# A change to a kernel

A Trainium2 kernel in raw Bass. Each change is traced through the code before it is run; then its result is given, and at the end why.

## The inputs

From the reference program:

~~~python
D_MODEL = 1024
BATCH = 1
SEQ = 256
DEPTH = 1
DEC_BATCH = 8
DEC_SEQ = 1
PAST_LEN = 1024
PAGE_SIZE = 128
HEAD_DIM = 64
A_HEADS = 8
A_WIDTH = A_HEADS * HEAD_DIM
A_DECAY_RANK = 64
A_ICLR_RANK = 64
A_GATE_RANK = 128
A_GN_EPS = 64e-5
B_HEADS = 8
B_KV_HEADS = 2
B_GROUP = B_HEADS // B_KV_HEADS
B_WIDTH = B_HEADS * HEAD_DIM
KV_WIDTH = B_KV_HEADS * HEAD_DIM
CMP_BLOCK = 32
CMP_HIDDEN = 128
SEL_BLOCK = 64
SEL_RATIO = SEL_BLOCK // CMP_BLOCK
TOP_N = 16
WINDOW = 512
Q_BLOCK = 128
FORCE_SCORE = 1e4
N_BUCKETS = 32
MAX_EXACT = N_BUCKETS // 2
MAX_DISTANCE = 1024
N_EXPERTS = 32
TOP_K = 4
D_FF = 1024
SWIGLU_ALPHA = 1.702
SWIGLU_LIMIT = 7.0
MOE_CHUNK = 128
NORM_EPS = 1e-6
NEG_INF = -1e30
A_COLS = (A_WIDTH, A_WIDTH, A_WIDTH, A_DECAY_RANK, A_ICLR_RANK, A_GATE_RANK)
A_PROJ = 3 * A_WIDTH + A_DECAY_RANK + A_ICLR_RANK + A_GATE_RANK
B_PROJ = B_WIDTH + 6 * KV_WIDTH + 3 * B_HEADS
GATE_PROJ = 2 * D_MODEL
MIX_COLS = (A_PROJ, B_PROJ, GATE_PROJ)
~~~

The reference program's inputs, by name, type and shape:

~~~text
x_prompt: float32 [1, 256, 1024]
x_sample: float32 [8, 1, 1024]
cache_cmp_kv: float32 [1, 80, 128, 2, 2, 64]
cache_sel_kv: float32 [1, 80, 128, 2, 2, 64]
state_win_kv: float32 [1, 8, 512, 2, 2, 64]
state_rwkv: float32 [1, 8, 8, 64, 64]
state_rwkv_shift: float32 [1, 8, 1792]
page_table: int32 [8, 8]
norm_attn: float32 [1, 1024]
w_in: float32 [1, 1024, 5144]
mu_shift: float32 [1, 1792]
w0: float32 [1, 512]
w_decay_up: float32 [1, 64, 512]
a0: float32 [1, 512]
w_iclr_up: float32 [1, 64, 512]
w_gate_up: float32 [1, 128, 512]
k_k: float32 [1, 512]
k_a: float32 [1, 512]
r_k: float32 [1, 8, 64]
ln_x_w: float32 [1, 512]
ln_x_b: float32 [1, 512]
pe_cmp_k: float32 [1, 32, 64]
pe_cmp_v: float32 [1, 32, 64]
w_cmp_k1: float32 [1, 2048, 128]
w_cmp_k2: float32 [1, 128, 64]
w_cmp_v1: float32 [1, 2048, 128]
w_cmp_v2: float32 [1, 128, 64]
rel_bias: float32 [32, 8]
w_br_a: float32 [1, 512, 1024]
w_br_b: float32 [1, 512, 1024]
w_out: float32 [1, 1024, 1024]
norm_ffn: float32 [1, 1024]
w_router: float32 [1, 1024, 32]
b_router: float32 [1, 32]
w_up: float32 [1, 32, 1024, 2048]
b_up: float32 [1, 32, 2048]
w_down: float32 [1, 32, 1024, 1024]
b_down: float32 [1, 32, 1024]
norm_final: float32 [1024]
~~~

## The kernel

This version passes the check below. Parts that the changes do not touch are left out, as marked.

~~~python
import math
from contextlib import ExitStack
import numpy as np
import concourse.bass as bass
from concourse import mybir
F32 = mybir.dt.float32
BF16 = mybir.dt.bfloat16
I32 = mybir.dt.int32
U32 = mybir.dt.uint32
ALU = mybir.AluOpType
ACT = mybir.ActivationFunctionType
AX = mybir.AxisListType.X
P = 128
D = 1024
KD = D // P
# ... lines 16 to 18 left out
HD = 64
# ... lines 20 to 78 left out
def build(nc, a, o, scratch):
    ctx = ExitStack()
    with ctx:
# ... lines 82 to 114 left out
        after = P
# ... lines 116 to 139 left out
        ring_in = {2 * i: sem(f"ring_in{i}", True) for i in range(8)}
        def slot_of(k):
            return pairs[k // 2][:, k % 2, :]
        def upper_weights(sp, e, parts):
            for q in parts:
                sp.dma_start(pairs[q][:], a["w_up"][0][e, 256 * q:256 * q + 256, :].rearrange("(p c) n -> p c n", c=2)).then_inc(ring_in[2 * q], 16)
        def lower_weights(sp, e):
            for j in range(2):
                slot = 8 + 4 * e + 2 * j
                sp.dma_start(pairs[slot // 2][:], a["w_down"][0][e, 512 * j:512 * j + 512, :].rearrange("(p b c) n -> p b (c n)", b=2, c=2)).then_inc(ring_in[slot], 16)
# ... lines 150 to 170 left out
        def cmp_piece(pool, p):
            src = a["cache_cmp_kv"][0].rearrange("n (q s r) a g d -> (n q s) (r a g d)", q=4, s=8)
            for t in range(2):
                pool.indirect_dma_start(C["raw"][p][:, t, :], None, src,
                                        bass.IndirectOffsetOnAxis(ap=C["idx"][:, p, t:t + 1], axis=0)).then_inc(C["raw_in"][p], 16)
        def cmp_weights(sp, dst, late, done, paced=False):
            for i, name in enumerate("kv"):
                for g, gs in enumerate(halves_of):
                    if paced and i + g:
                        sp.wait_ge(done, 16 * (2 * i + g))
                    sp.dma_start(dst[gs, i], a[f"w_cmp_{name}1"][0][1024 * late:1024 * late + 1024, :].rearrange("(r d) n -> d r n", d=HD)).then_inc(done, 16)
# ... lines 182 to 188 left out
        def rwkv():
            C["w1"], C["w2"] = sb(front, "w_cmp1", [P, 2, 16, P]), sb(front, "w_cmp2", [P, 2, HD])
            C["idx"] = sb(front, "block_rows", [P, 8, 2], U32)
# ... lines 192 to 195 left out
            late = gT[:].rearrange("p a b -> p (a b)")
            C["raw"] = [z.rearrange("p (t c) -> p t c", t=2) for z in (xf[:, 0:2048], late[:, 0:2048])]
# ... lines 198 to 201 left out
            C["sS"] = late[:, 2048:4096].rearrange("p (i j) -> p i j", j=HD)
# ... lines 203 to 217 left out
        def project(ps, ar, q, wc, av, br, vt, ktt, r, k, v):
            with nc.Block() as block, ExitStack() as st:
# ... lines 220 to 245 left out
                prmT, pv, hTp, hT_ok = sem("prm_turned"), sem("prev_turned"), sem("h_turned"), sem("h_ready")
# ... lines 247 to 322 left out
                def _(act):
# ... lines 324 to 357 left out
                    def lora_out(i):
# ... lines 359 to 363 left out
                        elif i < 8:
# ... lines 365 to 397 left out
                def _(dve):
# ... lines 399 to 483 left out
                    for p in range(8):
                        ts_(C["idx"][:, p, :], pages[:], 32.0, cols8[:, p:p + 1], ALU.mult, ALU.add).then_inc(C["idx_ok"], 1)
# ... lines 486 to 494 left out
                def _(pe):
# ... lines 496 to 581 left out
                    for i, src in enumerate((wsm[:], kk[:, :, TP:T], cum[:, :, TP:T], q["k2"][:, :, TP:T], v[:, :, TP:T], r[:, :, TP:T])):
                        if i < 2:
                            pe.wait_ge(kv_ok, i + 5)
                        elif i < 4:
# ... lines 586 to 604 left out
        def rwkv_chunks(ar, q, bk, wc, av, br, vt, ktt, r, v):
            with nc.Block() as block, ExitStack() as st:
# ... lines 607 to 743 left out
                def _(pe):
# ... lines 745 to 812 left out
                    def added(lo, lh, rh, start, ok):
                        for tt in range(2):
# ... lines 815 to 817 left out
                            if ok is not None:
                                mm.then_inc(ok, 1)
                    pe.wait_ge(bonus_ok, 4)
                    added(6, ktt, vt, True, None)
# ... lines 822 to 827 left out
                    added(4, vt, RK, True, None)
# ... lines 829 to 836 left out
                    added(6, br[:, :, 0, :], wu[:, :, 1, :], False, nd)
                    added(4, wu[:, :, 1, :], br[:, :, 1, :], False, None)
# ... lines 839 to 886 left out
        def compress(sel, rows, qg, hot, B0, B1, gtok, bin_):
            with nc.Block() as block, ExitStack() as st:
# ... lines 889 to 965 left out
                def _(act):
# ... lines 967 to 969 left out
                    for b in range(NR // 2):
# ... lines 971 to 978 left out
                        for i in (i for i, at in enumerate(at_half) if at // 2 == b and i in on_act):
# ... lines 980 to 982 left out
                            elif i == 8:
                                copy(y[:, :, TP:T], banks[3][:, 0:4 * TS].rearrange("p (m t) -> p m t", m=4)).then_inc(set_a, 1)
                            elif i >= 13:
# ... lines 986 to 1000 left out
                def _(dve):
# ... lines 1002 to 1004 left out
                    def sample_half(task):
# ... lines 1006 to 1012 left out
                        elif t == 1:
                            step(nc.vector.reduce_sum(sa[:, hs], tmp, axis=AX))
                            step(tt_(S, S, keys(w_), ALU.mult))
                        elif t == 2:
                            step(tt_(tmp, vals(sa), keys(b_), ALU.mult))
                        elif t == 3:
                            step(tt_(S, S, tmp, ALU.subtract))
                        elif t == 4:
                            step(tt_(tmp, vals(val), keys(k_), ALU.mult))
                        elif t == 5:
                            step(tt_(S, S, tmp, ALU.add), s_parts)
                        elif t == 6:
# ... lines 1025 to 1078 left out
                def _(pe):
# ... lines 1080 to 1089 left out
                    def setup(i):
# ... lines 1091 to 1098 left out
                        elif i < 7:
# ... lines 1100 to 1103 left out
                        elif i == 7:
                            for t, (t0, n) in enumerate(TILES):
                                mm = nc.tensor.transpose(banks[3][0:n, 32 * t:32 * t + 24], tile_of(GT)[0:24, t0:t0 + n], ident[0:24, 0:24])
                        elif i == 8:
# ... lines 1108 to 1110 left out
                        elif i < 13:
# ... lines 1112 to 1370 left out
        def attend_samples(sel, qg, B1, sc_, sel_in, br_in):
            with nc.Block() as block, ExitStack() as st:
# ... lines 1373 to 1378 left out
                parts = spare[:, 1281:1281 + 16 * HD].rearrange("p (a d) -> p a d", d=HD)
# ... lines 1380 to 1398 left out
                sexp, ptd, pte_a, pte_d, pv, y_ok, yt = (
                    sem("s_" + n) for n in ("exp", "p_turned", "pT_act", "pT_dve", "pv", "y_ready", "y_turned"))
# ... lines 1401 to 1440 left out
                def _(dve):
# ... lines 1442 to 1506 left out
                    step(tt_(parts[:, 12:16, :], vnew[:].rearrange("p i (g d) -> p (i g) d", g=2), by_d(coef[:, 3, :]), ALU.mult))
                    dve.wait_ge(pv, 1)
                    for br in range(3):
                        step(tt_(parts[:, 4 * br:4 * br + 4, :], banks[br][:, 0:2 * P].rearrange("p (a d) -> p a d", d=HD), by_d(coef[:, br, :]), ALU.mult))
                    nc.vector.reduce_sum(y[:], parts.rearrange("p a d -> p d a"), axis=AX).then_inc(y_ok, 1)
                @block.tensor
                def _(pe):
# ... lines 1514 to 1529 left out
                    def turn(gi):
                        j, c = groups[gi]
                        for k in range(4):
# ... lines 1533 to 1539 left out
                            elif u - 4 in by_act:
# ... lines 1541 to 1599 left out
        def merge(sel, br_in):
            with nc.Block() as block, ExitStack() as st:
# ... lines 1602 to 1609 left out
                ab, mix_ok, od, oe, twice_ok, wr_ok, sqd, partd, part_a, part_d, x_clear = (sem("mg_" + n) for n in (
                    "ab", "mix_ready", "out", "xT_ready", "twice_ready", "router_scaled", "squares", "parts", "logits_read", "squares_read", "x_cleared"))
# ... lines 1612 to 1683 left out
                    pe.wait_ge(mix_ok, KD - 1)
                    pe.wait_ge(wo_in, 16 * KD)
                    pe.wait_ge(x_again, 48)
                    pe.wait_ge(twice_ok, 1)
                    for m in range(KD):
                        if m >= 2:
                            pe.wait_ge(oe, m - 1)
                        for c in range(KD):
                            if m == 0 and c == KD - 1:
                                pe.wait_ge(mix_ok, KD)
                            mmul(banks[m % 2][:, 0:T], wo(c)[:, P * m:P * m + P], mix[:, c, :], start=(c == 0), stop=False)
                        for t, (t0, n) in enumerate(TILES):
                            mm = mmul(banks[m % 2][:, t0:t0 + n], x[:, t, P * m:P * m + P], twice[:, 0:n], start=False, stop=(t == 2))
                        mm.then_inc(od, 1)
                    pe.wait_ge(wr_ok, 1)
                    for m in range(KD):
                        gs = slice(NEXP * (m % 4), NEXP * (m % 4) + NEXP)
                        pe.wait_ge(oe, m + 1)
                        mm = mmul(banks[2][gs, 0:T], wr[:, m, :], xT[:, m, :], start=(m < 4), stop=(m >= 4))
                    mm.then_inc(partd, 1)
                    for m in range(KD):
                        gs = slice(NEXP * (m % 4), NEXP * (m % 4) + NEXP)
                        pe.wait_ge(sqd, m + 1)
                        mm = mmul(banks[3][gs, 0:T], R["rk"][:, 1, 0:NEXP], sqT[m], start=(m < 4), stop=(m >= 4))
                    mm.then_inc(partd, 1)
                    filled(banks[7], 1)
        B, S = {}, {}
        def expert_buffers():
            front.close()
            sb(moe, "ex_all", [P, (TEMPS - BASE) // 4])
            work = at("ex_work", [P, 8, 512], BASE)
            B["bias"], B["pick"] = bias_rows, bias_picks
            for name, shape, dt, place in (("picks", [3 * NEXP, SLOTS], F32, BASE + 28832), ("kept", [P, 2, D], F32, BASE + 16384),
                                           ("si", [P, 1], U32, BASE + 29344), ("tw", [P, 2], F32, BASE + 29376),
                                           ("own", [P, 3, SLOTS], F32, BASE + 29408), ("place", [P, 3, NEXP], F32, BASE + 30176),
                                           ("x0", [P, 512], F32, SPARE), ("rows2", [TS, D], F32, BASE + 4 * KD * T),
                                           ("iota", [P, 3 * P], F32, SPARE), ("back", [P, 3 * P], F32, SPARE + 1536)):
                B[name] = at("ex_" + name, shape, place, dt)
            B["pick_up"], B["pick_down"] = B["picks"][0:2 * NEXP, :], B["picks"][2 * NEXP:3 * NEXP, :]
            B["low_bias"], B["kept_samples"] = bias_rows[2 * NEXP:3 * NEXP, :], bias_rows[3 * NEXP:3 * NEXP + TS, :]
            for i, name in enumerate(("h", "g", "lin", "sig", "y", "xg")):
                B[name] = work[:, i]
            for i, name in enumerate(("hT", "xT")):
                B[name] = work[:, 6 + i].rearrange("p (a b) -> p a b", a=4)
            for n in ("up_used", "down_used", "x_in", "x_turned", "xT_ready", "up_done", "g_ready", "sig_ready", "h_ready",
                      "h_turned", "hT_ready", "down_done", "y_ready", "tw_read", "back_ready", "comb", "added", "u_read", "idx", "pick_up", "pick_down", "rows_stored", "table_read", "routes_done", "ninth_in",
                      "kept", "own_ready", "picked", "xg_ready"):
                S[n] = sem("ex_" + n)
        def route(st):
            h = [B["kept"][:, 0, :], B["kept"][:, 1, :], B["rows2"]]
            row_banks = [banks[i] for i in (0, 1, 2, 3, 7, 0)]
            xT, lparts, fold = M["xT"], M["part"], M["fold"]
            wr, br, num, rk, dest = (R[z] for z in ("wr", "br", "num", "rk", "dest"))
            ss, top_d = sb(st, "ffn_ss", [P, 3]), sb(st, "top_below", [P, 3, TOPK])
            SMALL = BASE + 4 * KD * T + 4 * D
            lg, asg, rank = (at(n, [P, 3, NEXP], SMALL + 12 * NEXP * i) for i, n in enumerate(("logits", "assigned", "rank")))
            top, topi, topf = sb(st, "top8", [P, 3, 8]), sb(st, "top8_i", [P, 3, 8], U32), sb(st, "top8_f", [P, 3, 8])
            tsum = sb(st, "top_sum", [P, 3])
            cnt, extra = sb(st, "counts", [P, NEXP]), sb(st, "extra", [P, NEXP])
            tmp = sb(st, "route_tmp", [P, NEXP])
            part, slot, ocol, first = (sb(st, "rt_" + n, [P, 3, TOPK]) for n in ("part", "slot", "ocol", "first"))
            cell = at("cells", [P, 3, TOPK, 2, NEXP], SPARE + 3072)
            more_cell = at("more_cells", [P, 3, TOPK, 2, MORE], SPARE + 3072)
            ohr, xeq = at("one_hot_times", [P, 3, TOPK, NEXP], SPARE + 6144), at("extra_hit", [P, 3, TOPK, MORE], SPARE + 7680)
            own = at("first_rows", [P, 3, SLOTS], SPARE + 7680)
            oh = at("one_hot", [P, 3, TOPK, NEXP], SPARE + 8448)
            rki, base = at("rt_rank_k", [P, 3, TOPK], SPARE + 9984), at("extra_base", [P, NEXP], SPARE + 10048)
            hit = xT[:].rearrange("p a b -> p (a b)")[:, 0:3 * TOPK * P].rearrange("p (a b c) -> p a b c", a=3, b=TOPK)
            rows_f, empty = (at(n, [P, NCHUNK], SMALL + 36 * NEXP + 4 * NCHUNK * i) for i, n in enumerate(("rows_f", "rows_empty")))
            ov = sb(st, "over_f", [1, 2 * MORE])
            wl, upto = at("over_w", [1, MORE, NEXP], BASE), sb(st, "over_upto", [1, NEXP])
            warm = sb(st, "table_of_exp", [P, 1])
            ss_ok, more_chain = Signal("ss_cleared"), Signal("rt_more_step")
            ms, root, h_ok, td, te, lgd, rkd = (sem("rt_" + n) for n in (
                "ms", "root", "h_ready", "turned", "x_ready", "logits", "ranks"))
            more_ok, more_tab, more_rows = (sem("rt_more_" + n) for n in ("cells", "table", "rows"))
            own_ok, first_d, first_ok = (sem("rt_first_" + n) for n in ("pick", "summed", "rows"))
            rst_ok, msd, asg_ok, mxr, ex, cell_ok, tab = (sem("rt_" + n) for n in (
                "rms_ready", "mean_squares", "assigned_ready", "below_ready", "exp", "cells_ready", "table"))
            def sp_routes(sp):
                sp.dma_start(ninth[:], a["w_up"][0][1, 0:256, :].rearrange("(p c) n -> p c n", c=2)).then_inc(S["ninth_in"], 16)
            def act_routes(act):
                act.wait_ge(ms, 2)
                nc.scalar.activation(ss[:], ss[:], ACT.Sqrt).then_inc(root, 1)
                nc.scalar.activation(warm[:], ident[:, 0:1], ACT.Exp)
                def own_rows(i):
                    t, n, cols = i // 2, TILES[i // 2][1], slice(512 * (i % 2), 512 * (i % 2) + 512)
                    nc.scalar.activation(x[0:n, t, cols], row_banks[i][0:n, :], ACT.Copy).then_inc(te, 1)
                def rows_out(i):
                    t, n, cols = i // 2, TILES[i // 2][1], slice(512 * (i % 2), 512 * (i % 2) + 512)
                    act.wait_ge(td, i + 1)
# ... lines 1775 to 1778 left out
                    if i % 2:
                        t0 = TILES[t][0]
                        act.wait_ge(h_ok, i + 1)
                        act.dma_start(scratch["h"][t0:t0 + n, :], h[t][0:n, :]).then_inc(S["rows_stored"], 16)
# ... lines 1783 to 1792 left out
            def dve_routes(dve):
# ... lines 1794 to 1827 left out
                nc.vector.tensor_copy(B["pick_up"], B["pick"][0:2 * NEXP, 0:1].to_broadcast([2 * NEXP, SLOTS])).then_inc(S["pick_up"], 1)
                nc.vector.tensor_copy(B["pick_down"], B["pick"][2 * NEXP:3 * NEXP, 0:1].to_broadcast([NEXP, SLOTS])).then_inc(S["pick_down"], 1)
# ... lines 1830 to 1845 left out
                table_rows(step, banks[7], 0, NEXP, S["table_read"])
# ... lines 1847 to 1861 left out
                nc.vector.tensor_copy(over[:], ov[:]).then_inc(S["routes_done"], 1)
                dve.wait_ge(S["routes_done"], 1)
# ... lines 1864 to 1899 left out
            def pool_routes(pool):
                pool.wait_ge(S["rows_stored"], 48)
# ... lines 1902 to 1914 left out
            def pe_routes(pe, upper_bias):
# ... lines 1916 to 1960 left out
                def later_tables():
                    table(1)
                    table(2).then_inc(tab, 1)
                return later_tables
            return sp_routes, pool_routes, act_routes, dve_routes, pe_routes, gains, dve_routes_more, pool_routes_more, pe_routes_more
        def experts():
            with ExitStack() as st:
                expert_tiles(B, S, st, *route(st))
            moe.close()
        def halves(table):
            return table.rearrange("t (c d) -> (t c) d", c=2)
        def expert_tiles(B, S, st, sp_routes, pool_routes, act_routes, dve_routes, pe_routes, gains, dve_routes_more, pool_routes_more, pe_routes_more):
            early_banks = ((2, 7), (2, 4), (0, 2), (0, 3), (1, 5), (1, 6))
            late_banks = ((2, 4), (2, 2), (0, 3), (0, 5), (1, 0), (1, 1))
            LATE = 6
            linear_ok = sem("ex_linear_ready")
            root_in = sb(st, "root_table", [P, 1])
            names = ("w", "x_in", "x_turned", "xT", "up", "g", "lin", "sig", "l", "h", "h_turned", "hT", "down", "y_ready", "comb", "idx", "pick", "tw", "back", "added")
            w_in, x_in, x_turned, xT_ready, up_done, g_ready, lin_ready, sig_ready, l_ok, h_ready, h_turned, hT_ready, \
                down_done, y_ready, comb_ok, idx, pick_ok, tw_read, back_ok, added = (sem("more_" + n) for n in names)
            y = B["y"]
            sums = ((0, 2), (0, 3), (1, 5), (1, 6), (2, 7), (2, 0))
            sq_out, y_out = ([slot_of(k)[:, D * c:D * c + D] for k, c in at_] for at_ in (((12, 0), (12, 1), (13, 0)), ((13, 1), (14, 0), (14, 1))))
            gained = slot_of(15)[0:TS, 0:D]
            ss, eps = sb(st, "final_ss", [P, 2, 3]), sb(st, "final_eps", [P, 1])
            sq, root, z_ok, s_ok, eps_ok = (sem("fin_" + n) for n in ("squares", "roots", "sample_gained", "sample_scale", "eps"))
            y_ok = [sem(f"fin_y_ready{t}") for t in range(3)]
            norm_order = (2, 0, 1)
            def summed(eng, again, i):
                if again:
                    eng.wait_ge(added, 6 * MORE)
                else:
                    eng.wait_ge(S["added"], 6 * (NEXP - 1) + 2 * i + 2)
            def more_of(eng):
                return eng.value_load(over[0:1, 0:1], min_val=0, max_val=MORE)
            def each(eng, tile, count=None, routes_more=None, done=None):
                with eng.If((more_of(eng) if count is None else count) > 0):
                    if routes_more is not None:
                        routes_more(eng)
                    tile(0, eng.value_load(over[0:1, MORE:MORE + 1], min_val=0, max_val=NEXP - 1), True)
                    with eng.Fori(1, MORE) as c:
                        tile(c, eng.value_load(over[0:1, bass.ds(c + MORE, 1)], min_val=0, max_val=NEXP - 1), False)
                    if done is not None:
                        done(eng)
            with nc.Block() as block:
# ... lines 2006 to 2017 stand in the diff
                                         a["w_up"][0][bass.ds(e, 1), 256 * q:256 * q + 256, :].rearrange("e (p c) n -> (e p) c n", c=2)
                                         ).then_inc(ring_in[2 * q], 16)
                    def down(e, half, wait):
                        for j in range(2):
                            slot = 8 + 4 * half + 2 * j
                            if wait and j < 1:
                                sp.wait_ge(S["down_used"], 1 * (e - 2) + j + 1)
                            elif wait:
                                sp.wait_ge(S["down_done"], e - 1)
# ... lines 2027 to 2034 stand in the diff
                    with sp.Fori(2, NEXP // 2) as pair:
                        for half in range(2):
                            up(2 * pair + half, True)
                            down(2 * pair + half, half, True)
                    def further(c, e, first):
                        if not first:
                            sp.wait_ge(down_done, c)
                        for k in range(8):
                            sp.dma_start(slot_of(k), a["w_up"][0][bass.ds(e, 1), P * k:P * k + P, :].rearrange("e p n -> (e p) n")).then_inc(w_in, 16)
                            sp.dma_start(slot_of(8 + k // 2)[:, D * (k % 2):D * (k % 2) + D],
                                         a["w_down"][0][bass.ds(e, 1), P * k:P * k + P, :].rearrange("e p n -> (e p) n")).then_inc(w_in, 16)
                    sp.wait_ge(S["down_done"], NEXP)
                    def normed_again(sp):
                        for t in norm_order:
                            sp.wait_ge(y_ok[t], 2)
                    each(sp, further, None, None, normed_again)
                    for t in norm_order:
                        t0, n = TILES[t]
                        sp.wait_ge(y_ok[t], 1)
                        dst = o["y_p"][0, t0:t0 + n, :] if t < 2 else o["y_s"][:, 0, :]
                        sp.dma_start(dst, y_out[t][0:n]).then_inc(outs.sem, 16)
                        outs.n += 16
                    sp.wait_ge(win_copied, 16)
                    sp.wait_ge(outs.sem, outs.n)
                @block.gpsimd
                def _(pool):
                    step = stepper(pool, pool_chain)
                    last_row = pool.to_reg(2 * T - 1)
                    def gather(e, n, wait):
                        if wait:
                            pool.wait_ge(S["x_in"], 16 * (e - 1))
                        nc.gpsimd.tensor_copy(B["si"][:], src_row[:, bass.ds(e, 1)]).then_inc(S["idx"], 1)
                        pool.wait_ge(S["idx"], n)
                        if wait:
                            pool.wait_ge(S["x_turned"], e)
                        pool.nop(nofuse=True)
                        pool.indirect_dma_start(B["xg"][:], None, halves(scratch["h"]), bass.IndirectOffsetOnAxis(ap=B["si"][:, 0:1], axis=0),
                                                bounds_check=last_row, oob_is_err=False).then_inc(S["x_in"], 16)
                    pool_routes(pool)
                    step(nc.gpsimd.memset(B["xg"][:], 0.0))
                    pool.wait_ge(S["table_read"], 1)
                    gather(1, 1, False)
                    with pool.Fori(1, LATE) as e:
                        gather(e + 1, e + 1, True)
                    def further(c, e, first):
                        nc.gpsimd.tensor_copy(B["si"][:], src_row[:, bass.ds(c + NEXP, 1)]).then_inc(idx, 1)
                        pool.wait_ge(idx, c + 1)
# ... lines 2082 to 2096 left out
                def _(act):
                    act_routes(act)
                    def turned_h(e):
                        act.wait_ge(S["h_turned"], e + 1)
                        nc.scalar.activation(B["hT"][:].rearrange("p a b -> p (a b)"), banks[7][:], ACT.Copy).then_inc(S["hT_ready"], 1)
# ... lines 2102 to 2104 left out
                    def rows(e, wait):
                        act.wait_ge(S["down_done"], e + 1)
                        if wait:
                            act.wait_ge(S["comb"], 3 * e)
                        nc.scalar.activation(B["y"][:], banks[4][:], ACT.Copy).then_inc(S["y_ready"], 1)
# ... lines 2110 to 2133 left out
                    def further(c, e, first):
                        act.wait_ge(g_ready, c + 1)
                        nc.scalar.activation(B["sig"][:], B["g"][:], ACT.Sigmoid, scale=1.702).then_inc(sig_ready, 1)
                        act.wait_ge(h_turned, c + 1)
                        copy(B["hT"][:].rearrange("p a b -> p (a b)"), banks[7]).then_inc(hT_ready, 1)
                        act.wait_ge(down_done, c + 1)
                        copy(y[:], banks[4]).then_inc(y_ready, 1)
# ... lines 2141 to 2149 left out
                        nc.scalar.activation(y_out[2][0:TS], gained, ACT.Copy, scale=ss[0:TS, again, 2:3]).then_inc(y_ok[2], 1)
                    def normed_again(act):
                        norm(1)
                    act.wait_ge(eps_ok, 2)
                    norm(0)
                    each(act, further, None, None, normed_again)
                @block.vector
                def _(dve):
                    g, lin, h = B["g"], B["lin"], B["h"]
                    dve_routes(dve)
                    def gained_x(e):
                        dve.wait_ge(S["x_turned"], e + 1)
                        gains(banks[6])
                    def back(e):
                        nc.vector.tensor_copy(B["tw"][:], slot_tw[:, bass.ds(e, 1), :].rearrange("p c j -> p (c j)")).then_inc(S["tw_read"], 1)
                        dve.wait_ge(S["tw_read"], e + 1)
                        nc.vector.tensor_scalar(B["back"][:], B["iota"][:], B["tw"][:, 0:1], B["tw"][:, 1:2], ALU.is_equal, ALU.mult).then_inc(S["back_ready"], 1)
                    def adds(e, wait, to):
                        if wait:
                            dve.wait_ge(S["added"], 6 * e)
                        for i, (t, bank) in enumerate(to):
                            n = TILES[t][1]
                            dve.wait_ge(S["comb"], 3 * e + i // 2 + 1)
                            dst = x[0:n, t, 512 * (i % 2):512 * (i % 2) + 512]
                            nc.vector.tensor_tensor(dst, banks[bank][0:n, :], dst, ALU.add).then_inc(S["added"], 1)
                    def pick_upper(e):
                        nc.vector.tensor_copy(B["pick_up"], B["pick"][0:2 * NEXP, bass.ds(e, 1)].to_broadcast([2 * NEXP, SLOTS])).then_inc(S["pick_up"], 1)
                    def pick_lower(e):
                        dve.wait_ge(S["down_done"], e)
                        nc.vector.tensor_copy(B["pick_down"], B["pick"][2 * NEXP:3 * NEXP, bass.ds(e, 1)].to_broadcast([NEXP, SLOTS])).then_inc(S["pick_down"], 1)
                    def tile(e, picks=True):
                        dve.wait_ge(S["up_done"], e + 1)
                        nc.vector.tensor_scalar(g[:], banks[0][:], 7.0, None, ALU.min).then_inc(S["g_ready"], 1)
                        nc.vector.tensor_scalar(lin[:], banks[1][:], 7.0, -7.0, ALU.min, ALU.max).then_inc(S["u_read"], 1)
                        dve.wait_ge(S["g_ready"], e + 1)
                        dve.wait_ge(S["u_read"], e + 1)
                        nc.vector.scalar_tensor_tensor(lin[:], lin[:], 1.0, g[:], ALU.add, ALU.mult).then_inc(linear_ok, 1)
                        dve.wait_ge(linear_ok, e + 1)
                        dve.wait_ge(S["sig_ready"], e + 1)
                        nc.vector.tensor_tensor(h[:], lin[:], B["sig"][:], ALU.mult).then_inc(S["h_ready"], 1)
                        if picks:
                            pick_upper(e + 1)
# ... lines 2192 to 2198 stand in the diff
                    tile(1)
                    gained_x(2)
                    pick_lower(1)
                    adds(0, False, early_banks)
                    back(1)
                    tile(2)
                    gained_x(3)
                    pick_lower(2)
                    with dve.Fori(3, LATE) as e:
                        adds(e - 2, True, early_banks)
                        back(e - 1)
                        tile(e)
                        gained_x(e + 1)
                        pick_lower(e)
                    adds(LATE - 2, True, late_banks)
                    back(LATE - 1)
                    def own_rows(e):
                        nc.vector.tensor_tensor(B["own"][:], R["num"][:, 1:SLOTS + 1].unsqueeze(1).to_broadcast([P, 3, SLOTS]),
                                                B["place"][:, :, bass.ds(e, 1)].to_broadcast([P, 3, SLOTS]), ALU.is_equal).then_inc(S["own_ready"], 1)
                    def expert(e, more):
                        pick_lower(e)
                        tile(e)
                        adds(e - 1, True, late_banks)
                        if more:
                            dve.wait_ge(S["picked"], e + 1 - LATE)
                            own_rows(e + 2)
                        gained_x(e + 1)
                        back(e)
                    own_rows(LATE + 1)
                    with dve.Fori(LATE, NEXP - 2) as e:
                        expert(e, True)
                    expert(NEXP - 2, False)
                    nc.vector.memset(ss[:], 0.0).then_inc(eps_ok, 1)
                    nc.vector.memset(eps[:], NORM_EPS).then_inc(eps_ok, 1)
                    pick_lower(NEXP - 1)
                    tile(NEXP - 1)
                    adds(NEXP - 2, True, late_banks)
                    back(NEXP - 1)
                    more_tiles = more_of(dve)
                    adds(NEXP - 1, True, late_banks)
                    step = stepper(dve, dve_chain)
                    def norm(again):
# ... lines 2241 to 2250 left out
                    dve.wait_ge(S["added"], 6 * NEXP)
                    norm(0)
                    def further(c, e, first):
                        if not first:
                            dve.wait_ge(down_done, c)
# ... lines 2256 to 2271 left out
                        nc.vector.tensor_copy(B["tw"][:], slot_tw[:, bass.ds(c + NEXP, 1), :].rearrange("p c j -> p (c j)")).then_inc(tw_read, 1)
                        dve.wait_ge(tw_read, c + 1)
                        nc.vector.tensor_scalar(B["back"][:], B["iota"][:], B["tw"][:, 0:1], B["tw"][:, 1:2], ALU.is_equal, ALU.mult).then_inc(back_ok, 1)
                        dve.wait_ge(comb_ok, c + 1)
                        for i, (t, bank) in enumerate(sums):
                            n = TILES[t][1]
                            dst = x[0:n, t, 512 * (i % 2):512 * (i % 2) + 512]
                            nc.vector.tensor_tensor(dst, banks[bank][0:n, :], dst, ALU.add).then_inc(added, 1)
                        dve.wait_ge(added, 6 * (c + 1))
                    each(dve, further, more_tiles, dve_routes_more, normed_again)
                @block.tensor
                def _(pe):
                    mmul = nc.tensor.matmul
                    def turn_x(e, back=False, picked=False):
# ... lines 2286 to 2289 left out
                        if back:
                            pe.wait_ge(S["added"], 6 * (e - 2))
                        for k in range(4):
                            mm = nc.tensor.transpose(banks[6][:, P * k:P * k + P], B["xg"][:, 256 * (k // 2):256 * (k // 2) + 256].rearrange("s (p c) -> s c p", c=2)[:, k % 2, :], ident)
                        mm.then_inc(S["x_turned"], 1)
                    def turn_h(e):
                        pe.wait_ge(S["h_ready"], e + 1)
                        for k in range(4):
                            mm = nc.tensor.transpose(banks[7][:, P * k:P * k + P], B["h"][:].rearrange("s (p c) -> s c p", c=4)[:, k, :], ident)
                        mm.then_inc(S["h_turned"], 1)
                    def comb(e, wait, to, read=None):
                        pe.wait_ge(S["y_ready"], e + 1)
                        pe.wait_ge(S["back_ready"], e + 1)
                        if wait:
                            pe.wait_ge(S["added"], 6 * e)
                        for i, (t, bank) in enumerate(to):
                            if bank == 0:
                                pe.wait_ge(S["u_read"], read)
                            hs = slice(SLOTS * (i % 2), SLOTS * (i % 2) + SLOTS)
                            mm = mmul(banks[bank], B["back"][hs, P * t:P * t + P], B["y"][hs, :], start=True, stop=True)
                            if i % 2:
                                mm.then_inc(S["comb"], 1)
                    halves_of_bank = [(g, slice(SLOTS * g, SLOTS * g + SLOTS), slice(512 * g, 512 * g + 512)) for g in range(2)]
                    def lower_bias(start):
                        for g, rows_, cols_ in halves_of_bank:
                            mm = mmul(banks[4][rows_, :], B["pick_down"], B["low_bias"][:, cols_], start=start, stop=not start)
                        return mm
                    def upper_bias(e):
                        pe.wait_ge(S["pick_up"], e + 1)
                        for n in (0, 2, 1, 3):
                            lo, es = SLOTS * (n % 2), slice(NEXP * (n // 2), NEXP * (n // 2) + NEXP)
                            mmul(banks[n // 2][lo:lo + SLOTS, :], B["pick_up"][es, :], B["bias"][es, 512 * (n % 2):512 * (n % 2) + 512], start=True, stop=False)
                    def biases(e, lower, pick):
                        if lower:
                            pe.wait_ge(S["pick_down"], e)
                        pe.wait_ge(S["added"], 6 * (e - 1))
                        pe.wait_ge(S["pick_up"], e + 1)
                        if pick:
                            pe.wait_ge(S["xT_ready"], e + 1)
                            pe.wait_ge(S["own_ready"], e + 1 - LATE)
                        if lower:
                            lower_bias(False).then_inc(S["down_done"], 1)
                        upper_bias(e)
                        if pick:
                            for g, rows_, cols_ in halves_of_bank:
                                mmul(banks[6][rows_, :], B["own"][3 * NEXP:3 * NEXP + TS, 2, :], B["kept_samples"][:, cols_], start=True, stop=False)
                    def picked(t):
# ... lines 2337 to 2343 stand in the diff
                            upper_bias(e)
                        pe.wait_ge(S["xT_ready"], e + 1)
                        for k in range(KD):
                            if back and k == 2:
# ... lines 2348 to 2354 stand in the diff
                            if first_pair is not None and k == 0:
# ... lines 2356 to 2368 stand in the diff
                        pe.wait_ge(ring_in[8 + 4 * half + 2 * j], 16 * (pair + 1))
                        for c in range(4):
                            k = 4 * j + c
                            for n in range(2):
                                mm = mmul(banks[4][SLOTS * n:SLOTS * n + SLOTS, :], B["hT"][:, k % 4, SLOTS * (k // 4):SLOTS * (k // 4) + SLOTS],
                                          slot_of(8 + 4 * half + 2 * j + c // 2)[:, D * (c % 2) + 512 * n:D * (c % 2) + 512 * n + 512],
                                          start=(bias_last and k == 0), stop=(not bias_last and k == KD - 1))
                        if j < 1:
                            mm.then_inc(S["down_used"], 1)
                        elif not bias_last:
                            mm.then_inc(S["down_done"], 1)
                    def down(e, pair, half, wait, late=False):
                        if wait:
                            pe.wait_ge(S["y_ready"], e)
                        if late:
                            pe.wait_ge(S["added"], 6 * (e - 1) + 1)
                        pe.wait_ge(S["pick_down"], e + 1)
                        lower_bias(True)
                        pe.wait_ge(S["hT_ready"], e + 1)
# ... lines 2388 to 2399 stand in the diff
                    turn_x(4, True)
                    down(2, 1, 0, True)
                    with pe.Fori(2, LATE // 2) as pair:
                        up(2 * pair, True, 2)
                        turn_x(2 * pair + 1, True)
                        down(2 * pair - 1, pair - 1, 1, True)
                        up(2 * pair + 1, True, 2)
                        turn_x(2 * pair + 2, True)
                        down(2 * pair, pair, 0, True)
                    comb(LATE - 2, True, late_banks, LATE)
                    turn_h(LATE - 1)
                    down(LATE - 1, LATE // 2 - 1, 1, True, True)
                    pe.wait_ge(S["kept"], 1)
                    biases(LATE, False, True)
                    def expert(e, pair, half):
                        up(e, True, 0, True)
                        comb(e - 1, True, late_banks, e + 1)
                        picked(0)
                        turn_h(e)
                        picked(1).then_inc(S["picked"], 1)
                        pe.wait_ge(S["y_ready"], e)
                        pe.wait_ge(S["added"], 6 * (e - 1) + 1)
                        pe.wait_ge(S["hT_ready"], e + 1)
                        lower(e, pair, half, 0, True)
                        turn_x(e + 1, False, True)
                        lower(e, pair, half, 1, True)
                    with pe.Fori(LATE // 2, NEXP // 2 - 1) as pair:
                        for half in range(2):
                            expert(2 * pair + half, pair, half)
                            biases(2 * pair + half + 1, True, True)
                    expert(NEXP - 2, NEXP // 2 - 1, 0)
                    biases(NEXP - 1, True, False)
                    up(NEXP - 1, True, 0, True)
                    comb(NEXP - 2, True, late_banks, NEXP)
                    turn_h(NEXP - 1)
                    down(NEXP - 1, NEXP // 2 - 1, 1, True, True)
                    comb(NEXP - 1, True, late_banks, NEXP)
                    def further(c, e, first):
                        if not first:
                            pe.wait_ge(added, 6 * c)
                        pe.wait_ge(x_in, 16 * (c + 1))
                        for k in range(4):
                            mm = nc.tensor.transpose(banks[6][:, P * k:P * k + P], B["xg"][:, P * k:P * k + P], ident)
# ... lines 2443 to 2446 left out
                        for n in range(4):
                            lo = SLOTS * (n % 2)
                            for k in range(KD):
                                mmul(banks[n // 2][lo:lo + SLOTS, :], B["xT"][:, k % 4, SLOTS * (k // 4):SLOTS * (k // 4) + SLOTS],
                                     slot_of(k)[:, 512 * n:512 * n + 512], start=(k == 0), stop=False)
                            mm = mmul(banks[n // 2][lo:lo + SLOTS, :], B["pick_up"][NEXP * (n // 2):NEXP * (n // 2) + NEXP, :],
# ... lines 2453 to 2457 left out
                        mm.then_inc(h_turned, 1)
                        pe.wait_ge(hT_ready, c + 1)
                        for n in range(2):
                            lo = SLOTS * n
                            for k in range(KD):
                                mmul(banks[4][lo:lo + SLOTS, :], B["hT"][:, k % 4, SLOTS * (k // 4):SLOTS * (k // 4) + SLOTS],
                                     slot_of(8 + k // 2)[:, D * (k % 2) + 512 * n:D * (k % 2) + 512 * n + 512], start=(k == 0), stop=False)
                            mm = mmul(banks[4][lo:lo + SLOTS, :], B["pick_down"], B["low_bias"][:, 512 * n:512 * n + 512], start=False, stop=True)
                        mm.then_inc(down_done, 1)
                        pe.wait_ge(y_ready, c + 1)
                        pe.wait_ge(back_ok, c + 1)
                        for i, (t, bank) in enumerate(sums):
                            hs = slice(SLOTS * (i % 2), SLOTS * (i % 2) + SLOTS)
                            mm = mmul(banks[bank], B["back"][hs, P * t:P * t + P], y[hs, :], start=True, stop=True)
                        mm.then_inc(comb_ok, 1)
                    pe.wait_ge(S["added"], 6 * NEXP)
# ... lines 2474 to 2484 left out
INS = ['x_prompt', 'x_sample', 'cache_cmp_kv', 'cache_sel_kv', 'state_win_kv', 'state_rwkv', 'state_rwkv_shift', 'page_table',
       'norm_attn', 'w_in', 'mu_shift', 'w0', 'w_decay_up', 'a0', 'w_iclr_up', 'w_gate_up', 'k_k', 'k_a', 'r_k', 'ln_x_w', 'ln_x_b',
       'pe_cmp_k', 'pe_cmp_v', 'w_cmp_k1', 'w_cmp_k2', 'w_cmp_v1', 'w_cmp_v2', 'rel_bias', 'w_br_a', 'w_br_b', 'w_out', 'norm_ffn',
       'w_router', 'b_router', 'w_up', 'b_up', 'w_down', 'b_down', 'norm_final']
# ... lines 2489 to 2508 left out
~~~

## The check

Each version is built for the chip and then run in the instruction-level simulator with its race detector on. The run must end, and the outputs must be finite and agree with the reference within bounds. A version can fail by a data race, a semaphore race, a deadlock, NaN or inf, wrong values, a read of memory that it has not written, or a refusal by the build. The simulator fills memory that was never written with NaN and refuses most reads of bytes that still belong to an earlier tile.

## Change 1, to the kernel above

~~~diff
--- before.py
+++ after.py
@@ -2006,12 +2006,10 @@
                 @block.sync
                 def _(sp):
                     sp_routes(sp)
-                    def up(e, wait, parts=range(4), first_free=False):
+                    def up(e, wait, parts=range(4)):
                         for q in parts:
-                            if first_free and q == 0:
-                                sp.wait_ge(S["up_used"], 1)
-                            elif wait and q < 3:
-                                sp.wait_ge(S["up_used"], 3 * (e - 1) + q + 1)
+                            if wait and q < 3:
+                                sp.wait_ge(S["up_used"], 3 * (e - 1) + q + 2)
                             elif wait:
                                 sp.wait_ge(S["up_done"], e)
                             sp.dma_start(pairs[q][:],
@@ -2027,8 +2025,12 @@
                             sp.dma_start(pairs[slot // 2][:],
                                          a["w_down"][0][bass.ds(e, 1), 512 * j:512 * j + 512, :].rearrange("e (p b c) n -> (e p) b (c n)", b=2, c=2)
                                          ).then_inc(ring_in[slot], 16)
+                    by_row = a["w_up"][0][2, 0:256, :].rearrange("(p c) n -> p c n", c=2)
+                    for c, landed in enumerate((ring_in[0], S["ninth_in"])):
+                        sp.wait_ge(S["up_used"], c + 1)
+                        sp.dma_start(slot_of(c), by_row[:, c, :]).then_inc(landed, 16)
                     up(1, True, (1, 2, 3))
-                    up(2, True, first_free=True)
+                    up(2, True, (1, 2, 3))
                     down(2, 0, True)
                     up(3, True)
                     down(3, 1, True)
@@ -2192,7 +2194,7 @@
                     back(0)
                     dve.wait_ge(S["rows_stored"], 48)
                     dve.wait_ge(S["kept"], 1)
-                    dve.wait_ge(S["up_used"], 1)
+                    dve.wait_ge(S["up_used"], 2)
                     pick_upper(1)
                     tile(0, False)
                     gained_x(1)
@@ -2337,7 +2339,7 @@
                         for g, rows_, cols_ in halves_of_bank:
                             mm = mmul(banks[6][rows_, :], B["own"][:, t, :], B["kept"][:, t, cols_], start=False, stop=(t == 1))
                         return mm
-                    def up(e, wait, back, late=False, first_pair=None, e_ninth=False, tables=None):
+                    def up(e, wait, back, late=False, first_pair=None, e_ninth=False, tables=None, first_by_row=False, halved=False):
                         if not late:
                             if wait:
                                 pe.wait_ge(S["u_read"], e)
@@ -2348,7 +2350,7 @@
                                 comb(e - 2, back > 1, early_banks)
                             if back and k == 4:
                                 pe.wait_ge(S["added"], 6 * (e - 2) + 1)
-                            if tables is not None and k == 2:
+                            if tables is not None and k == 4:
                                 tables()
                             if wait and not late and k == 4:
                                 turn_h(e - 1)
@@ -2356,13 +2358,15 @@
                                 pe.wait_ge(first_pair, 16)
                             elif k == 0:
                                 pe.wait_ge(ring_in[k], 16 * e)
+                                if halved:
+                                    pe.wait_ge(S["ninth_in"], 32)
                             elif k % 2 == 0:
                                 pe.wait_ge(ring_in[k], 16 * (e + 1))
                             for n in range(4):
                                 lo = SLOTS * (n % 2)
                                 mm = mmul(banks[n // 2][lo:lo + SLOTS, :], B["xT"][:, k % 4, SLOTS * (k // 4):SLOTS * (k // 4) + SLOTS],
                                           (ninth[:, k, :] if e_ninth and k < 2 else slot_of(k))[:, 512 * n:512 * n + 512], start=False, stop=(k == KD - 1))
-                            if k % 2 and k < KD - 1:
+                            if k < KD - 1 and (k % 2 or first_by_row and k == 0):
                                 mm.then_inc(S["up_used"], 1)
                         mm.then_inc(S["up_done"], 1)
                     def lower(e, pair, half, j, bias_last):
@@ -2388,12 +2392,12 @@
                         for j in range(2):
                             lower(e, pair, half, j, False)
                     later_tables = pe_routes(pe, upper_bias)
-                    up(0, False, 0, True, ring_in[0], tables=later_tables)
+                    up(0, False, 0, True, ring_in[0], tables=later_tables, first_by_row=True)
                     turn_x(1)
                     up(1, True, 0, False, S["ninth_in"], True)
                     turn_x(2)
                     down(0, 0, 0, False)
-                    up(2, True, 1)
+                    up(2, True, 1, halved=True)
                     turn_x(3, True)
                     down(1, 0, 1, True)
                     up(3, True, 2)
~~~

### Trace

1. Hunks in order.
- SP `up`: `first_free` goes. The wait for q<3 becomes `S["up_used"] >= 3*(e-1)+q+2`.
- SP prologue: pair 0 of expert 2 arrives as two DMAs, `slot_of(0)` on `ring_in[0]` and `slot_of(1)` on `S["ninth_in"]`, behind `up_used` 1 and 2. `up(2)` keeps parts 1 to 3.
- DVE: `up_used` 1 becomes 2 before `pick_upper(1)`.
- PE `up` signature: `first_by_row`, `halved`.
- PE: `tables()` moves from k==2 to k==4.
- PE: `halved` adds `ninth_in >= 32` at k==0. `first_by_row` adds an `up_used` increment at k==0.
- PE calls: expert 0 gets `first_by_row=True`, expert 2 gets `halved=True`.

2. Do the `up_used` counts still match? Expert 0 now increments after k = 0, 1, 3, 5, reaching 1, 2, 3, 4. Expert 1 gives 5, 6, 7 and expert 2 gives 8, 9, 10. Expert e-1 therefore frees pair q at 3(e-1)+q+2.
- `up(1)`, q=1: 3, expert 0's k=3. q=2: 4, k=5. q=3 waits `up_done >= 1`.
- `up(2)`, q=1: 6, expert 1's k=3. q=2: 7.
- `up(3)`, q=0: 8, expert 2's k=1.
- Expert 16, q=0: 47. Experts 0 to 14 give 46 and expert 15's k=1 gives 47.
- Expert 31, q=2: 94, against 1+3*31 = 94 after expert 30.
Every trip matches. The expression `k < KD - 1 and (k % 2 or first_by_row and k == 0)` excludes k=7 as before.

3. May expert 2 overwrite pair 0 this early? Expert 1 reads `ninth[:, k, :]` for k<2, so only expert 0 reads pair 0 before then. The k=0 increment sits on the n=3 matmul; the Trainium skill's TensorE page says matmuls complete in program order, so all four k=0 reads of `slot_of(0)` are finished at 1. The k=1 reads are finished at 2. While the c=0 DMA runs, PE reads `pairs[0][:, 1, :]`, which are different bytes. The write-after-read hazards are ordered.

4. Is the layout the same? `by_row` is `(p c) n -> p c n` over rows 0 to 255, and `by_row[:, c, :]` is [128, 2048], the shape of `slot_of(c)`. This equals the earlier full-pair load, row 2p+c at partition p. Both sides are plain HWDGE copies, so the operands are legal.

5. `ring_in[0]` values: expert 0 brings 16, and PE waits for `first_pair` 16 in `up(0)` before the k=0 matmuls whose increment releases the next DMA. The second DMA's 16 gives 32, which expert 2 awaits as `16 * e` = 32. Expert 3's load follows `up_used >= 8`, after PE's wait for 32, and brings 48 = 16*3. Each new DMA on this semaphore starts only after the earlier value was observed. No mixing occurs here.

6. `S["ninth_in"]` values: `sp_routes` issues the `ninth` load (+16) and no printed line on SP waits for it. The new c=1 DMA adds another 16 to the same semaphore. PE waits for 16 in `up(1, True, 0, False, S["ninth_in"], True)` and for 32 in `up(2, ..., halved=True)`. The total of 32 needs both DMAs whole, so the last wait is sound. What about the wait for 16?

7. The order around that wait: PE runs expert 0 k=0 and k=1 (`up_used` = 2), then k=2 to 7, `turn_x(1)`, then `up(1)` with `ninth_in >= 16`. SP passes `wait_ge(S["up_used"], 2)` right after expert 0's k=1 and issues the c=1 DMA. That is six k-steps before PE's wait. Up to k=1, the printed PE waits concern `ring_in[0]`, the biases and `xT_ready`; none covers `ninth_in`. So the second DMA can be in flight with the first not known to have landed.

8. Does being on the same SP queue order them? The Trainium skill's DMA page says completion is not FIFO per issuing engine. It also says that two DMAs in flight sharing one semaphore let a wait pass before the earlier one has fully landed, because the later one's per-engine completions fill the count. Here the first DMA could have contributed 15 and the second 1, or another mix. Then `ninth_in >= 16` passes with part of `ninth` not landed, and expert 1's k=0 and k=1 matmuls read it. In simulated time the first load starts much earlier and very probably finishes first, so values would likely be right. The ordering is still missing.

9. Could a hidden line close this? An earlier wait on `ninth_in` might stand in `pe_routes`, but no printed line needs one: only `up(1)` consumes `ninth`. Nearby semaphores support the concern. `ring_in` is one per slot, `y_ok` one per tile, and `wo_in` is awaited only at its full 16*KD.

10. Do the new waits form a cycle? SP holds `up(1)` part 1 behind `up_used` 2, but that part needs 3 anyway. DVE's wait for 2 needs PE's k=1, which needs pair 0 of expert 0, `xT` and the bias. `tables()` at k==4 follows k=2 and k=3, whose slots are already loaded for expert 0. The cell waits and the DVE wait on `tab` are in omitted lines. If DVE awaits `tab` before `up_used` 2, PE reaches `tables()` without needing anything after that wait. No cycle appears.

11. DVE's `up_used >= 2` guards `pick_up` against expert 0's `upper_bias`. Those bias matmuls precede the k=0 matmuls, so 1 or 2 is enough. Nothing at k=4 reads `pick_up` in the printed lines, and the tables' other operands are in the omitted part.

12. Weighing: counts, slot reuse, layout and liveness all close. The one open fault is `ninth_in`, where two unordered DMAs increment and an intermediate wait for 16 can be met by a mixture. The race detector should report that wait as a semaphore race, ahead of any wrong value. The remaining doubt is whether the detector treats DMAs of one queue as ordered, or an unseen wait on `ninth_in` exists. The forecast is a semaphore race.

Verdict before the run: it fails with a semaphore race (chance of passing: 32 in 100).

### Result

The version failed with a semaphore race.

~~~text
SemaphoreRace: PE (I-6260) waits for semaphore $153 ex_ninth_in >= 16, which can be met by SP (I-4880) (incremented it to 16) and also by SP (I-4884) (incremented it to 32): on hardware the wait may pass after either.
~~~

## Trying a fix

Steps 7 and 8 found it: PE I-6260 is expert 1's `first_pair` wait for 16 on `ex_ninth_in`; SP I-4880 is the `ninth` load, I-4884 the c=1 half. Both halves belong on `ring_in[0]`, awaited together at 48.

~~~diff
--- before.py
+++ after.py
@@ -2027,7 +2027,7 @@
                                          ).then_inc(ring_in[slot], 16)
                     by_row = a["w_up"][0][2, 0:256, :].rearrange("(p c) n -> p c n", c=2)
-                    for c, landed in enumerate((ring_in[0], S["ninth_in"])):
+                    for c in range(2):
                         sp.wait_ge(S["up_used"], c + 1)
-                        sp.dma_start(slot_of(c), by_row[:, c, :]).then_inc(landed, 16)
+                        sp.dma_start(slot_of(c), by_row[:, c, :]).then_inc(ring_in[0], 16)
                     up(1, True, (1, 2, 3))
                     up(2, True, (1, 2, 3))
@@ -2340,5 +2340,5 @@
                             mm = mmul(banks[6][rows_, :], B["own"][:, t, :], B["kept"][:, t, cols_], start=False, stop=(t == 1))
                         return mm
-                    def up(e, wait, back, late=False, first_pair=None, e_ninth=False, tables=None, first_by_row=False, halved=False):
+                    def up(e, wait, back, late=False, first_pair=None, e_ninth=False, tables=None, first_by_row=False):
                         if not late:
                             if wait:
@@ -2357,8 +2357,4 @@
                             if first_pair is not None and k == 0:
                                 pe.wait_ge(first_pair, 16)
-                            elif k == 0:
-                                pe.wait_ge(ring_in[k], 16 * e)
-                                if halved:
-                                    pe.wait_ge(S["ninth_in"], 32)
                             elif k % 2 == 0:
                                 pe.wait_ge(ring_in[k], 16 * (e + 1))
@@ -2398,5 +2394,5 @@
                     turn_x(2)
                     down(0, 0, 0, False)
-                    up(2, True, 1, halved=True)
+                    up(2, True, 1)
                     turn_x(3, True)
                     down(1, 0, 1, True)
~~~

`ninth_in` keeps one increment. `ring_in[0]` reaches 16 for expert 0, 48 after both halves and 64 for expert 3, which is `16 * (e + 1)` from expert 2 on. The halves start after PE's wait for 16, and expert 3's load starts after the wait for 48, so no wait can be met by a mixture. The remaining risk is the moved `tables()` call, whose operands stand in left-out lines, or a left-out reader of `ring_in[0]`. Chance of passing: 86 in 100.

The patched version passed the check.

The run confirms the cure: the race is gone and `ninth_in` again carries one load; the patched version was not run on a chip. Both row loads stay split and early, and PE already awaited both at k == 0, so no overlap is given up. The forecast's risk in the moved `tables()` call was a guess at left-out lines, and the check showed no fault there.

## Why change 1 failed

An increment that a `>=` wait does not count is safe when it is ordered after the wait, or after the increments that the wait counted. The tools apply that rule, and the Trainium skill's DMA page gives its ground: completion is not FIFO per issuing engine.

Before the change, `ninth_in` had one load in the printed lines. Change 1 added the c=1 half, which is ordered after neither PE's wait for 16 nor the landing of that load. On a chip a mix of the two loads' increments could let expert 1 read `ninth` before it has wholly landed (not run).

The trace in hindsight. The forecast was right and for the real cause. Steps 6 to 8 decided it. Recounted for the failing version: 47 for expert 16, 94 for expert 31, 32 and 48 on `ring_in[0]` all hold. Step 9 is false in "`ring_in` is one per slot": `{2 * i: ... for i in range(8)}` makes eight semaphores, one per pair of slots. Its conclusion is unaffected. The result settles both doubts of step 12: sharing a queue did not order these two DMAs for the detector, and no unseen wait ordered them. Steps 9 and 10 leaned on left-out lines; the patched version, which keeps the `tables()` move, shows no deadlock there.

To carry over. When a change sends another DMA to an existing semaphore, check, for every `>=` wait at a lower value, that before the new DMA is issued either the wait is known to have passed or the increments that it counts are known to have arrived. Otherwise add that order, or give the new DMA its own semaphore or one on which this holds.
